# A change to a kernel

A Trainium2 kernel in Tile. Each change is traced through the code before it is run; then its result is given, and at the end why.

## The inputs

From the reference program:

~~~python
D_MODEL = 1024
BATCH = 1
SEQ = 1024
DEPTH = 2
N_MIXERS = 2
CONV_EXPAND = 2
CONV_WIDTH = D_MODEL * CONV_EXPAND
CONV_K = 3
HEAD_DIM = 64
HEADS_PER_GROUP = D_MODEL // HEAD_DIM
DILATED_GROUPS = ((128, 1), (512, 4), (2048, 16))
N_GROUPS = len(DILATED_GROUPS)
ATTN_WIDTH = HEADS_PER_GROUP * HEAD_DIM
QKV_COLS = N_GROUPS * 3 * ATTN_WIDTH
BLOCK = 128
N_BUCKETS = 32
MAX_DISTANCE = 2048
EPS = 1e-6
N_CONV_LAYERS = (DEPTH + 1) // 2
N_ATTN_LAYERS = DEPTH // 2
kernel_name = "hybrid_shortconv_dilated_attn_trunk"
_drawn_inputs = setup_inputs
def setup_inputs(seed: int = 0) -> dict:
    key = jax.random.key(seed)
    ks = jax.random.split(key, 12)
    f32 = jnp.float32
    nc, na = N_CONV_LAYERS, N_ATTN_LAYERS
    x = jax.random.normal(ks[0], (BATCH, SEQ, D_MODEL), f32)
    conv_norm = 1.0 + 0.1 * jax.random.normal(ks[1], (nc, D_MODEL), f32)
    conv_w_in = jax.random.normal(ks[2], (nc, D_MODEL, 4 * CONV_WIDTH), f32) * D_MODEL ** -0.5
    conv_w = jax.random.normal(ks[3], (nc, CONV_K, CONV_WIDTH), f32) * CONV_K ** -0.5
    conv_w_out = jax.random.normal(ks[4], (nc, CONV_WIDTH, D_MODEL), f32) * CONV_WIDTH ** -0.5
    attn_norm = 1.0 + 0.1 * jax.random.normal(ks[5], (na, D_MODEL), f32)
    attn_w_in = jax.random.normal(ks[6], (na, D_MODEL, QKV_COLS + ATTN_WIDTH), f32) * D_MODEL ** -0.5
    attn_q_gain = 1.0 + 0.1 * jax.random.normal(ks[7], (na, N_GROUPS, HEAD_DIM), f32)
    attn_k_gain = 1.0 + 0.1 * jax.random.normal(ks[8], (na, N_GROUPS, HEAD_DIM), f32)
    attn_w_out = jax.random.normal(ks[9], (na, ATTN_WIDTH, D_MODEL), f32) * ATTN_WIDTH ** -0.5
    rel_bias = 0.5 * jax.random.normal(ks[10], (N_BUCKETS, N_GROUPS * HEADS_PER_GROUP), f32)
    return {"x": x, "conv_norm": conv_norm, "conv_w_in": conv_w_in, "conv_w": conv_w,
            "conv_w_out": conv_w_out, "attn_norm": attn_norm, "attn_w_in": attn_w_in,
            "attn_q_gain": attn_q_gain, "attn_k_gain": attn_k_gain, "attn_w_out": attn_w_out,
            "rel_bias": rel_bias}
def setup_inputs(seed=0):
    import zlib
    import numpy as np
    out = dict(_drawn_inputs(seed))
    spreads = {}
    factors = {'attn_norm': 4.017, 'attn_q_gain': 8.0, 'attn_k_gain': 8.0}
    for name, (base, spread) in spreads.items():
        noise = np.random.default_rng([zlib.crc32(name.encode()), seed]).standard_normal(out[name].shape)
        drawn = base * np.exp(spread * noise) if base else spread * noise
        out[name] = __import__('jax').numpy.asarray(drawn.astype(out[name].dtype))
    for name, factor in factors.items():
        out[name] = (out[name] * factor).astype(out[name].dtype)
    return out
~~~

## The kernel

This version passes the check below. Parts that the changes do not touch are left out, as marked.

~~~python
import math
from contextlib import ExitStack
import numpy as np
import concourse.bass as bass
import concourse.tile as tile
from concourse import mybir
from concourse._compat import with_exitstack
F32 = mybir.dt.float32
F32R = mybir.dt.float32r
I32 = mybir.dt.int32
AF = mybir.ActivationFunctionType
OP = mybir.AluOpType
AX = mybir.AxisListType
PSUM = bass.MemoryType.PSUM
DRAM = bass.MemoryType.DRAM
P = 128
D = 1024
S = 1024
KT = D // P
HALF = 512
# ... lines 21 to 24 left out
HP = H // 2
G = 3
# ... lines 27 to 29 left out
def trunk(ctx: ExitStack, tc: tile.TileContext, a, out):
    nc = tc.nc
    consts = ctx.enter_context(tc.tile_pool(name="consts", bufs=1))
    dram = ctx.enter_context(tc.tile_pool(name="dram", bufs=1, space=DRAM))
# ... lines 34 to 36 left out
    def const(name, shape):
        t = consts.tile(shape, F32, name=name)
        later.append((t, name))
# ... lines 40 to 43 left out
    def raw_row(src):
        raw = wp.tile([P, 1024], F32, name="wraw", tag="wraw", bufs=2)
        nc.sync.dma_start(raw, src)
        return raw
    def rsqrt(pool, src, n, name, y=None):
        if y is None:
# ... lines 50 to 59 left out
    ident = const("ident", [P, P])
# ... lines 61 to 63 left out
    gain = const("gain", [P, G, 2])
# ... lines 65 to 72 left out
    sqacc = consts.tile([P, S], F32, name="sqacc")
# ... lines 74 to 76 left out
    def stats(hf, pool, tmp):
        h4 = slice(4 * hf, 4 * hf + 4)
        ps = pool.tile([P, HALF], F32, name="st", tag="st")
        mean_square(tmp, sqacc, ps, 4, lambda t, j: t[:, hf * HALF + j * P:hf * HALF + (j + 1) * P])
        nc.vector.tensor_scalar(ms2[:, h4], ps[:, :4], 1.0 / D, EPS, op0=OP.mult, op1=OP.add)
        rsqrt(tmp, ms2[:, h4], 4, "rt", rtok[:, h4])
    def spread(hf, src, pool):
        cs = slice(hf * HALF, hf * HALF + HALF)
        pb = pool.tile([P, HALF], F32, name="st", tag="st")
        for j in range(4):
            b = hf * 4 + j
            nc.tensor.transpose(pb[:, j * P:(j + 1) * P], src[:, b:b + 1].to_broadcast([P, P]), ident)
        if src is rtok:
            nc.scalar.activation(R1[:, cs], pb, AF.Copy)
        else:
            mt = ftile()
            mc = mt.rearrange("p (c q) -> p c q", q=32)
            nc.vector.transpose(mc, pb.rearrange("p (c q) -> p c q", q=32))
            nc.vector.tensor_scalar(er2[:, hf * 16:(hf + 1) * 16], mc[:, :, 0], 8.0 * EPS, None, op0=OP.mult)
    R1 = sqacc
    x1d = dram.tile([KT, P, S], F32, name="x1d")
    vecd = dram.tile([G, H, 512], F32, name="vecd")
    sk0 = dram.tile([H, P * 385], F32, name="sk0")
    sk1 = dram.tile([H, P * 385], F32, name="sk1")
    sk2 = dram.tile([H, P * 257], F32, name="sk2")
    qkd = dram.tile([HP, G, 2, P, S], F32, name="qkd")
    vd = dram.tile([HP, G, 2, P, HALF], F32, name="vd")
    zd = dram.tile([HP, P, S], F32, name="zd")
    nld = dram.tile([HP, S, 2, 4], F32, name="nld")
    fd = dram.tile([HP, G, 2, S], F32, name="fd")
    ydc = dram.tile([2, NE, P, HALF], F32, name="ydc")
    def half(hf):
        return slice(hf * HALF, hf * HALF + HALF)
    def blk(t, g, b):
        if g == 0:
# ... lines 112 to 118 stand in the diff
            tc.tile_pool(name="pp", bufs=3, space=PSUM) as pp, tc.tile_pool(name="cps", bufs=4, space=PSUM) as cps, tc.tile_pool(name="cst", bufs=1, space=PSUM) as cst:
        R2 = sqacc
        B, X = {}, {}
        def block(slot):
            pool = sle if slot in "ef" else sl
            return pool.tile([P, 4, 2, HALF], F32R, name="blk" + slot, tag="blk" + slot)
        def ftile():
            t = fp.tile([P, HALF], F32, name="f", tag="f", bufs=12)
            return t
        def gtile():
            t = cp.tile([P, HALF], F32, name="g", tag="g", bufs=3)
            return t
        def raw_w(src, parts=1):
            t = wq.tile([P, 1024], F32, name="wr", tag="wr", bufs=2)
            for c in range(parts):
                cs = slice(c * 1024 // parts, (c + 1) * 1024 // parts)
                nc.sync.dma_start(t[:, cs], src[:, cs])
            return t
        def split_w(src):
            t = wq.tile([P, 2, HALF], F32R, name="ws", tag="ws", bufs=8)
            nc.scalar.activation(t[:, 0], src, AF.Copy)
            nc.vector.tensor_tensor(t[:, 1], src, t[:, 0].bitcast(F32), op=OP.subtract)
            return t
        def load_x(hf):
            for kt in range(KT):
                xt = X[hf, kt] = ftile()
                if kt % 4 == 0:
                    B[kt // 4, hf] = block("abfg"[2 * hf + kt // 4])
                nc.sync.dma_start(xt, a["x"][hf, kt])
                if hf == kt == 0:
                    r0 = raw_w(a["conv_w_in"][0, 0], 2)
                hi, lo = (B[kt // 4, hf][:, kt % 4, i] for i in range(2))
                nc.scalar.activation(hi, xt, AF.Copy, scale=g1[:, kt:kt + 1])
                nc.vector.scalar_tensor_tensor(lo, xt, g1[:, kt:kt + 1], hi.bitcast(F32), op0=OP.mult,
# ... lines 153 to 155 left out
                if hf == 0 and kt == 1:
                    W[0].append(split_w(r0[:, HALF:]))
                if hf == 1:
                    square(0, kt)
        def square(hf, kt):
            cs = slice(hf * HALF, hf * HALF + HALF)
            xt = X[hf, kt]
            if kt == 0:
                nc.scalar.activation(sqacc[:, cs], xt, AF.Square)
            else:
                nc.scalar.activation(xt, xt, AF.Square)
                nc.vector.tensor_tensor(sqacc[:, cs], sqacc[:, cs], xt, op=OP.add)
        def mixed(T):
# ... lines 169 to 178 left out
            for i in range(4):
# ... lines 180 to 188 left out
                fourth.append(a21)
# ... lines 190 to 194 left out
        def row_stats(hf):
            cs = slice(hf * HALF, hf * HALF + HALF)
# ... lines 197 to 201 left out
        def row_spread(hf):
            cs = slice(hf * HALF, hf * HALF + HALF)
            rt = rts[hf]
            pb = cst.tile([P, HALF], F32, name="st", tag="st")
            for j in range(4):
                nc.tensor.transpose(pb[:, j * P:(j + 1) * P], rt[:, j:j + 1].to_broadcast([P, P]), ident)
            nc.scalar.activation(R[:, cs], pb, AF.Copy)
            nc.scalar.activation(R2[:, cs], R[:, cs], AF.Square)
# ... lines 210 to 222 left out
        def skew(v, h0):
            sk, w = ((sk0, 384), (sk1, 384), (sk2, 256))[v]
            tc.keep_in_program_order(
                nc.gpsimd.dma_start(sk[h0:h0 + 4].rearrange("h (i m) -> i h m", m=w + 1)[:, :, :w],
                                    vecd[v, h0:h0 + 4][None, :, :w].to_broadcast([P, 4, w])))
        def prepare(s1_, s2_):
            w = {}
            r1, r2 = raw_w(s1_, 2), raw_w(s2_, 2)
            lo_, up_ = slice(0, HALF), slice(HALF, 1024)
# ... lines 232 to 253 left out
        def product(ps, w, b, new, end):
            for k in range(4):
                ws = slice(k * P, k * P + P)
# ... lines 257 to 268 left out
        def strassen(sources, pair, between, made):
# ... lines 270 to 272 left out
            for n in range(len(sources)):
                now = pair(n, w[n])
                nxt = prepare(*sources[n + 1]) if n + 1 < len(sources) else iter(())
                for at, (name, who) in enumerate(((1, now), (2, now), (4, last), (6, now), (5, now), (3, last), (7, now))):
                    if who is not None:
# ... lines 278 to 280 left out
                    if got is not None and len(w) == n + 1:
                        w.append(got)
# ... lines 283 to 285 left out
        with tc.tile_pool(name="rp", bufs=1, side="right") as rp, tc.tile_pool(name="cp", bufs=2, side="right") as cp, \
                tc.manual_schedule(engines={mybir.EngineType.PE}):
            R = rp.tile([P, S], F32, name="R")
            rel = cp.tile([33, G * H], F32, name="rel", tag="rel", bufs=1)
            VB, US, TS, SZ = {}, {}, {}, {}
            def vb_of(e):
                if e not in VB:
                    VB[e] = cp.tile([P, 2 + S], F32, name="vb", tag="vb")
                    nc.gpsimd.memset(VB[e][:, 0:2], 0.0)
                return VB[e]
            def gate_z(e, hf, z):
                nc.scalar.activation(z, z, AF.Silu)
                nc.gpsimd.tensor_tensor(z, z, R[:, half(hf)], op=OP.mult)
                SZ[e, hf] = z
            def taps(e, hf):
                t = gtile()
                o, vb = hf * HALF, VB[e]
                nc.scalar.activation(t, vb[:, o:o + HALF], AF.Copy, scale=cw[:, e, 0:1])
                nc.vector.scalar_tensor_tensor(t, vb[:, o + 1:o + 1 + HALF], cw[:, e, 1:2], t, op0=OP.mult, op1=OP.add)
                nc.vector.scalar_tensor_tensor(t, vb[:, o + 2:o + 2 + HALF], cw[:, e, 2:3], t, op0=OP.mult, op1=OP.add)
# ... lines 306 to 312 left out
            def products(k, hf, pool=cps):
                ps = pool.tile([P, HALF], F32, name="pp", tag="pp")
                for kt in range(KT):
                    w, b = W[k][kt // 4], B[kt // 4, hf]
                    ws = slice(kt % 4 * P, kt % 4 * P + P)
# ... lines 318 to 321 left out
            def evac(e, k, hf, ps):
                cs = half(hf)
                if k == 0:
                    US[e, hf] = ftile()
                    nc.vector.tensor_tensor(US[e, hf], ps, R2[:, cs], op=OP.mult)
                elif k == 1:
                    nc.vector.tensor_tensor(vb_of(e)[:, 2 + hf * HALF:2 + hf * HALF + HALF], ps, US[e, hf], op=OP.mult)
                elif k == 2:
                    z = ftile()
                    nc.vector.tensor_tensor(z, ps, R[:, cs], op=OP.mult)
# ... lines 332 to 374 left out
            def pair(n, w):
# ... lines 376 to 381 left out
                def p2():
# ... lines 383 to 385 left out
                    if pr == 0:
                        nc.gpsimd.tensor_tensor(c11, c11, R2[:, half(0)], op=OP.mult)
                        US[e, 0] = c11
                    else:
                        nc.gpsimd.tensor_tensor(c11, c11, R[:, half(0)], op=OP.mult)
# ... lines 391 to 407 left out
                def p3():
                    product(v["z"], w[3], B[1, 1], False, True)
                    c12 = added(v["z"], v["u2"])
                    if pr == 0:
                        nc.gpsimd.tensor_tensor(c12, c12, R2[:, half(1)], op=OP.mult)
                        nc.vector.tensor_tensor(vb_of(e)[:, 2 + HALF:2 + S], v["c22"], c12, op=OP.mult)
                        taps(e, 1)
                    else:
                        nc.gpsimd.tensor_tensor(c12, c12, R[:, half(1)], op=OP.mult)
# ... lines 417 to 432 left out
        with tc.tile_pool(name="ev", bufs=1, side="right", reuse_waits="tile") as ev, tc.tile_pool(name="xb", bufs=1, side="right", reuse_waits="tile") as xb, \
                tc.tile_pool(name="sm", bufs=2, side="right", reuse_waits="tile") as sm, \
# ... lines 435 to 438 left out
            def parts_of(dst, i, src, scale=None):
                hi, lo = dst[:, i, 0], dst[:, i, 1]
                if scale is None:
                    nc.scalar.activation(hi, src, AF.Copy)
                    nc.vector.tensor_tensor(lo, src, hi.bitcast(F32), op=OP.subtract)
                else:
                    nc.scalar.activation(hi, src, AF.Copy, scale=scale)
                    nc.vector.scalar_tensor_tensor(lo, src, scale, hi.bitcast(F32), op0=OP.mult, op1=OP.subtract)
# ... lines 447 to 455 left out
            def x1_tile(hf, kt):
                t = ftile()
                nc.sync.dma_start(t, x1d[kt, :, half(hf)])
# ... lines 459 to 461 left out
            def chunk(hf, dt, q):
# ... lines 463 to 465 left out
                for k in range(4):
                    ws = slice(k * P, k * P + P)
# ... lines 468 to 470 left out
            def row(hf, dt):
                cs = half(hf)
# ... lines 473 to 476 left out
                nc.gpsimd.dma_start(x1d[dt, :, cs], x1)
# ... lines 478 to 497 left out
                if dt == 0:
                    nc.scalar.activation(sqacc[:, cs], x1, AF.Square)
                else:
                    sq = ftile()
                    nc.scalar.activation(sq, x1, AF.Square)
                    nc.gpsimd.tensor_tensor(sqacc[:, cs], sqacc[:, cs], sq, op=OP.add)
# ... lines 504 to 516 left out
            for hf in range(2):
                for dt in order[:2]:
                    WO[dt, 1] = out_w(dt, 1)
                for q in range(4):
                    for dt in order[:2]:
                        chunk(hf, dt, q)
                for n, dt in enumerate(order):
                    if n > 1:
                        for c in range(2):
                            WO[dt, c] = out_w(dt, c)
                        if hf == 0 and n == KT - 1:
                            next_half(0)
                        for q in range(4):
                            chunk(hf, dt, q)
                            if hf == 0 and n == KT - 1 and q < 3:
                                next_half(q + 1)
                    row(hf, dt)
                    if hf == 1 and n == 2:
                        stats(0, cst, sm)
                    elif hf == 1 and n == 3:
                        spread(0, rtok, cst)
                    elif hf == 1 and n == 4:
                        spread(0, ms2, cst)
            units = [(hp, g) for hp in range(HP) for g in range(G)]
            pairs = []
            for m in range(12):
                pairs += [("qk",) + units[2 * m], ("qk",) + units[2 * m + 1]]
                pairs += [("z", 2 * (m // 3 - 1))] if m in (3, 6) else []
                pairs += [("v", 2 * m)]
            pairs += [("z", 4), ("z", 6)]
            def sources(p):
                if p[0] == "qk":
                    return [a["wqk"][p[1], p[2], i] for i in range(2)]
                if p[0] == "v":
# ... lines 551 to 565 stand in the diff
                kind = p[0]
                v, u = {}, {}
                def got(col, hf, t, ps=None):
                    cs = half(hf)
                    if kind == "qk":
                        if ps is not None:
                            t = copied(ps)
                        u[col, hf] = t
                        if "st" not in u:
                            u["st"] = sm.tile([P, 2, 32], F32, name="st", tag="st")
                        sq = ftile()
                        nc.scalar.activation(sq, t, AF.Square)
                        nc.vector.tensor_reduce(out=u["st"][:, col, hf * 16:(hf + 1) * 16],
                                                in_=sq.rearrange("p (c q) -> p c q", q=32), op=OP.add, axis=AX.X,
# ... lines 580 to 589 stand in the diff
                            nc.vector.tensor_tensor(t, ps, R1[:, cs], op=OP.mult)
                        else:
                            nc.gpsimd.tensor_tensor(t, t, R1[:, cs], op=OP.mult)
                        nc.scalar.activation(t, t, AF.Silu)
                        nc.gpsimd.dma_start(zd[p[1] + col, :, cs], t)
                def norm():
                    pst = cst.tile([P, HALF], F32, name="st", tag="st")
                    nc.tensor.matmul(pst[:, :64], swap, u["st"].rearrange("p w c -> p (w c)"), start=True, stop=True)
                    ag = sm.tile([P, 2, 32], F32, name="ag", tag="ag", bufs=1)
                    nc.vector.scalar_tensor_tensor(ag, pst[:, :64].rearrange("p (w c) -> p w c", w=2), 8.0 / 64,
# ... lines 600 to 607 stand in the diff
                            rb = ftile()
# ... lines 609 to 622 stand in the diff
                    if q:
                        pv = cps.tile([P, 4, P], F32, name="pp", tag="pp")
                    else:
                        pv = cst.tile([P, 4, P], F32, name="st", tag="st")
                    for i in range(4):
                        nc.tensor.transpose(pv[:, i], blk(vt, g, 4 * q + i), ident)
                    o = ftile()
                    if q:
                        nc.vector.tensor_copy(o, pv.rearrange("p a b -> p (a b)"))
                    else:
                        nc.scalar.activation(o, pv.rearrange("p a b -> p (a b)"), AF.Copy)
                    nc.gpsimd.dma_start(vd[hp, g, q], o)
                if kind == "qk":
                    due[n + 2, 0] = [norm]
                elif kind == "v":
                    for i in range(4):
                        due[n + 2, i + 1] = [lambda i=i: turn(i // 2, i % 2)]
                def p1():
                    v["x"] = pp.tile([P, HALF], F32, name="pp", tag="pp")
                    product(v["x"], w[1], B[0, 0], True, True)
                    v["m1"] = copied(v["x"])
                def p2():
                    z = cps.tile([P, HALF], F32, name="pp", tag="pp")
                    product(z, w[2], B[1, 0], True, True)
                    got(0, 0, added(z, v["m1"]))
                def p6():
                    product(v["x"], w[6], T[2], False, True)
                    v["u2"] = copied(v["x"])
                def p5():
                    v["z"] = cps.tile([P, HALF], F32, name="pp", tag="pp")
                    product(v["z"], w[5], T[1], True, True)
                def p7():
                    product(v["x"], w[7], T[3], False, True)
                    got(1, 1, added(v["z"], copied(v["x"])))
# ... lines 657 to 696 left out
    wp = ctx.enter_context(tc.tile_pool(name="wp", bufs=4, reuse_waits="tile"))
    with tc.tile_pool(name="sp", bufs=1, space=PSUM) as sp, tc.tile_pool(name="ptp", bufs=2, space=PSUM) as ptp, \
# ... lines 699 to 701 left out
            tc.tile_pool(name="sm", bufs=2, reuse_waits="tile") as sm, \
            tc.manual_schedule(engines={getattr(mybir.EngineType, e)
                                        for e in ("PE", "DVE", "Activation", "Pool", "SP")}):
        def parts_tile():
            t = ap.tile([P, 2, S], F32R, name="y2", tag="y2", bufs=7)
            return t
        QK, VS, SZ, y2, part = {}, {}, {}, {}, {}
        acc = [ap.tile([P, S], F32, name="acc", tag=f"acc{dt}", bufs=1) for dt in range(KT)]
        def loads(hp, g):
            QK[hp, g] = [ap.tile([P, S], F32, name="qk", tag="qk", bufs=6) for _ in range(2)]
            for i in range(2):
                nc.sync.dma_start(QK[hp, g][i], qkd[hp, g, i])
            if g == 2:
                SZ[hp] = ap.tile([P, S], F32, name="sz", tag="sz", bufs=2)
                nc.sync.dma_start(SZ[hp], zd[hp])
        def load_v(hp, g):
            VS[hp, g] = ap.tile([P, 8, P], F32, name="V", tag="V", bufs=3)
            for q in range(2):
                nc.sync.dma_start(VS[hp, g][:, 4 * q:4 * q + 4].rearrange("p a b -> p (a b)"), vd[hp, g, q])
        banks = [sp.tile([P, 4, P], F32, name="ps", tag=f"ps{i}") for i in range(3)]
        for t in banks:
            nc.vector.memset(t, 0.0)
        turns = [0]
        def scores():
            turns[0] += 1
            return banks[turns[0] % 3]
        O = {}
        flip = [0]
        def copy(dst, src, s):
            flip[0] += 1
            if s == 0 and flip[0] % 4 == 1:
                nc.vector.tensor_copy(dst, src)
            else:
                nc.scalar.activation(dst, src, AF.Copy)
        def attention(hp, g):
            u = {}
# ... lines 738 to 749 stand in the diff
                u["nl"] = sm.tile([P, 8, 4], F32, name="nl", tag="nl", bufs=3)
            def nml(j, s):
                return u["nl"][:, j, s:s + 1], u["nl"][:, j, 2 + s:3 + s]
            def make(js, first):
                c, xs, pts = [], [], []
                def A():
                    if first:
                        begin()
# ... lines 758 to 766 stand in the diff
                        for s, hs in enumerate((lo, up)):
                            out_ = ps[s][:, x0:x0 + nk].rearrange("p a b -> p (a b)")
                            if alone:
                                nc.tensor.matmul(out_, q[hs, b * P:(b + 1) * P], k[hs, kv], start=True, stop=True)
                        if not alone:
                            for h in range(2):
                                for s, hs in enumerate((lo, up)):
                                    nc.tensor.matmul(ps[s][64 * h:64 * h + 64, x0:x0 + 2].rearrange("p a b -> p (a b)")
                                                     [:, 64 * h:64 * h + 192],
# ... lines 776 to 789 stand in the diff
                def B():
                    n = len(c)
                    for s in range(2):
                        pt = ptp.tile([P, 4, P], F32, name="pt", tag="pt")
                        for i in range(n):
                            nc.tensor.transpose(pt[:, i], xs[s][:, c[i][0]], ident)
                        pts.append(ap.tile([P, 4, P], F32, name="pts", tag="pts", bufs=6))
                        copy(pts[s][:, :n], pt[:, :n], s)
                def C():
                    for q in ((0, 1) if g == 2 else (js[0] // 4,)):
                        if js[0] == 0 or (g < 2 and js[0] == 4):
# ... lines 801 to 812 stand in the diff
                            nc.tensor.matmul(po[:, j % 4], V[:, vb, hs], pts[s][:, i], start=f, stop=l)
                    if js[-1] == 7 or (g < 2 and js[-1] == 3):
                        for q in ((0, 1) if g == 2 else (js[0] // 4,)):
                            finish(q)
                return [A, B, C]
# ... lines 818 to 828 stand in the diff
                    for n in range(2):
                        nc.gpsimd.dma_start(nld[hp, :, 1].rearrange("(n s c) e -> n s c e", n=2, c=4)[n],
                                            u["nl"][:, 4 * n:4 * n + 4])
            def weights():
                ml = u["ml"]
                nm = u["nl"][:, :, 0:2]
                f = sm.tile([P, 8, 3, 2], F32, name="f", tag="f", bufs=1)
                mx = sm.tile([P, 8, 1, 2], F32, name="mx", tag="mx", bufs=1)
                nc.vector.tensor_tensor(mx[:, :, 0], ml[:, :, 0, 0:2], ml[:, :, 1, 0:2], op=OP.min)
                nc.vector.tensor_tensor(mx[:, :, 0], mx[:, :, 0], nm, op=OP.min)
                nc.vector.tensor_tensor(f[:, :, 0:2], mx.to_broadcast([P, 8, 2, 2]), ml[:, :, :, 0:2], op=OP.subtract)
                nc.vector.tensor_tensor(f[:, :, 2], mx[:, :, 0], nm, op=OP.subtract)
                nc.scalar.activation(f, f, AF.Exp)
                u["f"] = f, mx
            def shares():
                ml = u["ml"]
                L = u["nl"][:, :, 2:4]
                f, mx = u["f"]
                den = sm.tile([P, 8, 3, 2], F32, name="den", tag="den", bufs=1)
                fo = u["fo"] = sm.tile([P, 3, 2, 8], F32, name="fo", tag="fo", bufs=1)
                nc.vector.tensor_tensor(den[:, :, 0:2], f[:, :, 0:2], ml[:, :, :, 2:4], op=OP.mult)
                nc.vector.tensor_tensor(den[:, :, 2], f[:, :, 2], L, op=OP.mult)
                nc.vector.tensor_tensor(den[:, :, 0], den[:, :, 0], den[:, :, 1], op=OP.add)
                nc.vector.tensor_tensor(mx[:, :, 0], den[:, :, 0], den[:, :, 2], op=OP.add)
# ... lines 853 to 859 stand in the diff
                    nc.gpsimd.dma_start(fb[hs], fd[hp, w, s][None, :].to_broadcast([64, S]))
            def scale(w):
                nc.vector.tensor_tensor(O[hp, w], O[hp, w], u["fb", w], op=OP.mult)
            def add(w):
                nc.gpsimd.tensor_tensor(O[hp, 1], O[hp, 1], O[hp, w], op=OP.add)
            def gate():
                nc.vector.tensor_tensor(SZ[hp], O[hp, 1], SZ[hp], op=OP.mult)
            def high():
                y2[hp] = parts_tile()
                nc.scalar.activation(y2[hp][:, 0], SZ[hp], AF.Copy)
            def low():
                nc.vector.tensor_tensor(y2[hp][:, 1], SZ[hp], y2[hp][:, 0].bitcast(F32), op=OP.subtract)
            def wide():
                for w in (2, 1, 0):
                    t = u["wide", w] = ap.tile([P, S], F32, name="qk", tag="qk", bufs=6)
                    t = t.rearrange("p (r s d) -> p r s d", r=8, s=2)
                    src = u["fo"][:, w].rearrange("p s r -> p r s")[:, :, :, None].to_broadcast([P, 8, 2, 64])
                    if w == 1:
                        nc.scalar.activation(t, src, AF.Copy)
# ... lines 879 to 890 stand in the diff
                    for w in (2, 1, 0):
                        nc.vector.tensor_tensor(O[hp, w][:, h], O[hp, w][:, h], u["fb", w], op=OP.mult)
                elif i == 1:
                    for w in (2, 0):
                        nc.vector.tensor_tensor(O[hp, 1][:, h], O[hp, 1][:, h], O[hp, w][:, h], op=OP.add)
                    nc.vector.tensor_tensor(z, O[hp, 1][:, h], z, op=OP.mult)
                    if hf == 0:
                        y2[hp] = [ap.tile([P, S], F32R, name="qk", tag="qk", bufs=6) for _ in range(2)]
                    nc.scalar.activation(y2[hp][0][:, h], z, AF.Copy)
                else:
# ... lines 901 to 907 stand in the diff
            end = steps[-1]
            end.setdefault(0 if g == 2 else 1, []).append(store)
            if g == 2:
                if hp == HP - 1:
                    steps[-2][3] = steps[-2].pop(LC)
                    end[3] = end.pop(LC)
                    todo = [(2, shares), (2, wide), (3, lambda: spread_last(0)), (3, lambda: last(0, 0)),
                            (3, lambda: last(0, 1))]
                    ending.update(turn=end.pop(LB)[0], weights=weights, spread=spread_last, last=last)
                else:
                    todo = [(LB, weights), (3, shares), (3, store_shares), (3, lambda: spread(2)),
                            (3, lambda: spread(1)), (3, lambda: spread(0)), (8, lambda: scale(2)),
                            (9, lambda: scale(1)), (9, lambda: add(2)), (10, lambda: scale(0)),
                            (10, lambda: add(0)), (12, gate), (12, high), (13, low)]
                for lag, f in todo:
                    end.setdefault(lag, []).append(f)
            return steps, prefetch
        LB, LC = 2, 4
        LD = 13
        W, ending = {}, {}
        def dense(ps, kts, dt, hf, first, last):
            ws, cs = slice(dt * P, dt * P + P), half(hf)
            for kt in kts:
                whi, wlo = W[kt][:, 0], W[kt][:, 1]
                hi, lo = y2[kt] if kt == HP - 1 else (y2[kt][:, 0], y2[kt][:, 1])
                nc.tensor.matmul(ps, whi[:, ws], hi[:, cs], start=first and kt == kts[0], stop=False)
                nc.tensor.matmul(ps, whi[:, ws], lo[:, cs], start=False, stop=False)
                nc.tensor.matmul(ps, wlo[:, ws], hi[:, cs], start=False, stop=last and kt == kts[-1])
        raws = {}
        def fetch(kt):
            raws[kt] = raw_row(a["wo"][kt])
        def split(kt):
            W[kt] = parts_tile()
# ... lines 941 to 943 left out
        def residual(dt, hf):
            nc.sync.dma_start(acc[dt][:, half(hf)], x1d[dt, :, half(hf)])
        def bank(name):
            if name in ("pd", "po"):
                return (pp1 if name == "pd" else opp).tile([P, HALF], F32, name=name, tag=name)
            t = scores() if name == "ps" else ptp.tile([P, 4, P], F32, name=name, tag=name)
            return t.rearrange("p a b -> p (a b)")
        sums = []
        def some(kts, dt, hf, name):
            ps = bank(name)
            dense(ps, kts, dt, hf, True, True)
            sums.append((ps, acc[dt][:, half(hf)]))
# ... lines 956 to 959 left out
        steps, at = [], {}
        for un in units:
# ... lines 962 to 967 left out
        tiles = [(dt, hf) for hf in range(2) for dt in range(KT)]
        def when(k, f, *x):
            begins.setdefault(k, []).append(lambda: f(*x))
        for un, (k, prefetch) in at.items():
            when(max(0, k - 2), load_v, *un)
        for i, (dt, hf) in enumerate(tiles):
            when(6 + 2 * i, residual, dt, hf)
        for r in range(3):
            k0 = at[2 * r + 2, 0][0] + LD
            k = k0
            for i, (dt, hf) in enumerate(tiles):
# ... lines 979 to 981 left out
                if i >= 14:
                    name = "po"
                extra.setdefault(k, []).append(lambda r=r, dt=dt, hf=hf, name=name:
# ... lines 985 to 1004 left out
                f()
            k += 1
        def close(ps, dt, hf):
            x = acc[dt][:, half(hf)]
            nc.vector.tensor_tensor(x, ps, x, op=OP.add)
            nc.sync.dma_start(out[dt, :, half(hf)], x)
        last = ending["last"]
        add_sums()
        first = [(dt, hf, bank(name)) for (dt, hf), name in zip(tiles, ("pt", "pt", "po", "po", "pd"))]
        for dt, hf, ps in first:
            dense(ps, (6,), dt, hf, True, False)
        ending["spread"](1)
        last(1, 0)
        last(0, 2)
        for dt, hf, ps in first:
            dense(ps, (7,), dt, hf, False, True)
        last(1, 1)
        for dt, hf, ps in first[:2]:
            close(ps, dt, hf)
        last(1, 2)
        for dt, hf, ps in first[2:]:
            close(ps, dt, hf)
        for i, (dt, hf) in enumerate(tiles[5:]):
            ps = bank(("ps", "ps", "ps", "pt", "pt", "po", "po", "pd", "ps", "ps", "ps")[i])
            dense(ps, (6, 7), dt, hf, True, True)
            close(ps, dt, hf)
def t5_bucket(dist):
    d = np.maximum(dist, 1).astype(np.float32)
    large = 16 + (np.log(d / np.float32(16)) / np.float32(math.log(2048 / 16)) * np.float32(16)).astype(np.int32)
    return np.where(dist < 16, dist, np.minimum(large, 31))
def onehots():
    oh = np.zeros((G, 33, 512), np.float32)
    m = np.arange(512)
    n = 127 - m
# ... lines 1039 to 1045 stand in the diff
    return oh
def blocks(w, kt, n):
    k, c = w.shape
    return np.ascontiguousarray(w.reshape(k // (kt * P), kt, P, c // n, n).transpose(3, 0, 2, 1, 4)
                                .reshape(c // n, k // (kt * P), P, kt * n))
def kernel(x, conv_norm, conv_w_in, conv_w, conv_w_out, attn_norm, attn_w_in, attn_q_gain, attn_k_gain, attn_w_out,
           rel_bias):
    import concourse.bacc as bacc
    from concourse.bass_utils import run_bass_kernel_spmd
    f = np.ascontiguousarray
    xT = np.asarray(x)[0].T
    wi = np.asarray(conv_w_in)[0].reshape(D, 4, NE, P)
    aw = np.asarray(attn_w_in)[0]
    qkv = aw[:, :G * 3 * D].reshape(D, G, 3, D)
    sw = np.zeros((P, P), np.float32)
    for p in range(P):
        sw[p, (p // 64) * 64 + p % 32] = 1.0
        sw[p, (p // 64) * 64 + 32 + p % 32] = 1.0
    arrays = {
        "x": f(xT.reshape(KT, P, 2, HALF).transpose(2, 0, 1, 3)),
        "conv_norm": f(np.asarray(conv_norm)[0].reshape(KT, P).T),
        "attn_norm": f(np.asarray(attn_norm)[0].reshape(KT, P).T),
        "conv_w_in": f(wi[:, [2, 1, 3, 0]].reshape(KT, P, 4, NE, P).transpose(3, 2, 1, 0, 4).reshape(NE, 4, P, D)),
        "conv_w": f(np.asarray(conv_w)[0].reshape(3, NE, P).transpose(2, 1, 0)),
        "conv_w_out": blocks(np.asarray(conv_w_out)[0], 8, P),
        "wqk": f(qkv[:, :, 0:2].reshape(KT, P, G, 2, HP, P).transpose(4, 2, 3, 1, 0, 5).reshape(HP, G, 2, P, D)),
        "wv": f(qkv[:, :, 2].reshape(KT, P, G, HP, P).transpose(3, 2, 1, 0, 4).reshape(HP, G, P, D)),
        "wz": blocks(aw[:, G * 3 * D:], 8, P)[:, 0],
        "wo": f(np.asarray(attn_w_out)[0].reshape(KT, P, D)),
        "gain": f(np.tile(np.stack([np.asarray(attn_q_gain)[0], np.asarray(attn_k_gain)[0]], 1), (1, 1, 2))
                  .transpose(2, 0, 1)),
        "rel_bias": f(np.asarray(rel_bias)),
        "onehot": onehots(),
        "ident": np.eye(P, dtype=np.float32),
# ... lines 1080 to 1084 left out
    o = nc.dram_tensor("out_x", (KT, P, S), F32, kind="ExternalOutput").ap()
# ... lines 1086 to 1088 left out
    return f(r.results[0]["out_x"].reshape(D, S).T).reshape(1, S, D)
~~~

## The check

Each version is built for the chip and then run in the instruction-level simulator with its race detector on. The run must end, and the outputs must be finite and agree with the reference within bounds. A version can fail by a data race, a semaphore race, a deadlock, NaN or inf, wrong values, a read of memory that it has not written, or a refusal by the build. The simulator fills memory that was never written with NaN and refuses most reads of bytes that still belong to an earlier tile. Tile gives a tile its slot at its first write; tiles of one tag take their slots in the order in which the code first writes them, while other ready work may be reordered; a deadlock over slots is found when the kernel is built. The race detector takes semaphore waits and drains, with what follows from them, as order. Queue order serves between TensorE's matmuls and transposes, except in the row-tile case below; on another engine it does not order a compute instruction's write after an earlier compute instruction's read, whatever the distance. It also counts as data races, when nothing orders them, two engines on one PSUM bank and 32-partition quadrant, reads included; two matmuls from different row tiles of one tiling mode into one bank and quadrant; and two Pool instructions in which different Q7 cores both read or both write the same 16 partitions, the cores being counted from each operand's start partition. A wait on an engine's compute instruction covers its earlier compute instructions. Most reads of SBUF or PSUM bytes last written under another tensor's name are refused, padding included.

## Change 1, to the kernel above

~~~diff
--- before.py
+++ after.py
@@ -112,7 +112,7 @@
             return t[:, b * P:(b + 1) * P]
         if g == 1:
             return t.rearrange("p (n s c) -> p c n s", n=2, c=4)[:, b // 2, b % 2]
-        return t.rearrange("p (i r) -> p r i", r=8)[:, b]
+        return t[:, b * P:(b + 1) * P]
     with tc.tile_pool(name="wq", bufs=1) as wq, tc.tile_pool(name="sle", bufs=1) as sle, \
             tc.tile_pool(name="sl", bufs=1) as sl, \
             tc.tile_pool(name="fp", bufs=1, side="right") as fp, \
@@ -551,15 +551,12 @@
                     return [a["wv"][units[p[1] + i]] for i in range(2)]
                 return [a["wz"][p[1] + i] for i in range(2)]
             space = {}
-            outs = [0]
             def spare():
                 if not space:
                     space["t"] = block("c").rearrange("p a b c -> p (a b c)").bitcast(F32)
                 return space["t"]
-            def out_tile():
-                outs[0] += 1
-                o = 2 * S + outs[0] % 4 * HALF
-                return spare()[:, o:o + HALF]
+            def out_tile(which):
+                return spare()[:, 2 * S + which * S:3 * S + which * S]
             due = {}
             def pair(n, w):
                 p = pairs[n]
@@ -580,10 +577,12 @@
                                                 apply_transpose=True)
                     elif kind == "v":
                         vt = spare()[:, col * S + hf * HALF:col * S + hf * HALF + HALF]
-                        if ps is not None:
-                            nc.vector.tensor_tensor(vt, ps, R1[:, cs], op=OP.mult)
-                        else:
-                            nc.gpsimd.tensor_tensor(vt, t, R1[:, cs], op=OP.mult)
+                        eng, t, r = (nc.vector, ps, R1[:, cs]) if ps is not None else (nc.gpsimd, t, R1[:, cs])
+                        if units[p[1] + col][1] == 2:
+                            vt = spare()[:, col * S:col * S + S].rearrange("p (r x i) -> p i x r", r=4, x=4)
+                            vt = vt[:, hf * 32:hf * 32 + 32]
+                            t, r = (y.rearrange("p (i x r) -> p i x r", x=4, r=4) for y in (t, r))
+                        eng.tensor_tensor(vt, t, r, op=OP.mult)
                     else:
                         if ps is not None:
                             t = ftile()
@@ -600,8 +599,6 @@
                                                    er2[:, None, :].to_broadcast([P, 2, 32]), op0=OP.mult, op1=OP.add)
                     ri = rsqrt(sm, ag.rearrange("p w c -> p (w c)"), 64, "ri")
                     hp, g = p[1:]
-                    c = (1, 4, 8)[g]
-                    m = HALF // c
                     for hf in range(2):
                         for which in range(2):
                             raw = u[which, hf]
@@ -609,14 +606,19 @@
                             nc.vector.transpose(rb.rearrange("p (c q) -> p c q", q=32),
                                                 ri[:, which * 32 + hf * 16:which * 32 + (hf + 1) * 16, None]
                                                 .to_broadcast([P, 16, 32]))
-                            o = out_tile()
-                            nc.vector.scalar_tensor_tensor(o.rearrange("p (c s) -> p s c", c=c),
-                                                           raw.rearrange("p (s c) -> p s c", c=c),
-                                                           gain[:, g, which:which + 1],
-                                                           rb.rearrange("p (s c) -> p s c", c=c),
+                            o = out_tile(which)
+                            if g == 2:
+                                o = o.rearrange("p (c i) -> p i c", c=16)[:, hf * 32:hf * 32 + 32]
+                                raw, rb = (y.rearrange("p (i c) -> p i c", c=16) for y in (raw, rb))
+                            else:
+                                c = (1, 4)[g]
+                                m = HALF // c
+                                o = o.rearrange("p (c s) -> p s c", c=c)[:, hf * m:hf * m + m]
+                                raw, rb = (y.rearrange("p (s c) -> p s c", c=c) for y in (raw, rb))
+                            nc.vector.scalar_tensor_tensor(o, raw, gain[:, g, which:which + 1], rb,
                                                            op0=OP.mult, op1=OP.mult)
-                            nc.gpsimd.dma_start(qkd[hp, g, which].rearrange("p (c s) -> p c s", c=c)
-                                                [:, :, hf * m:(hf + 1) * m], o.rearrange("p (c s) -> p c s", c=c))
+                    for which in range(2):
+                        nc.gpsimd.dma_start(qkd[hp, g, which], out_tile(which))
                 def turn(col, q):
                     hp, g = units[p[1] + col]
                     vt = spare()[:, col * S:col * S + S]
@@ -738,12 +740,15 @@
             lo, up = slice(0, 64), slice(64, 128)
             def prefetch():
                 bt = []
-                n = 128 if g == 2 else 256
                 sk, w = ((sk0, 384), (sk1, 384), (sk2, 256))[g]
                 for s in range(2):
                     b0 = ap.tile([P, 256], F32, name="bt", tag="bt", bufs=6)
-                    nc.sync.dma_start(b0[:, :n], sk[2 * hp + s, 127:127 + P * w]
-                                        .rearrange("(i m) -> i m", m=w)[:, :n])
+                    rows = sk[2 * hp + s, 127:127 + P * w].rearrange("(i m) -> i m", m=w)
+                    if g == 2:
+                        for hs in (lo, up):
+                            nc.sync.dma_start(b0[hs, :64], rows[:64, :64])
+                    else:
+                        nc.sync.dma_start(b0, rows[:, :256])
                     bt.append(b0)
                 u["bt"] = bt
             def begin():
@@ -758,9 +763,19 @@
                     q, k = QK[hp, g]
                     ps = [scores() for _ in range(2)]
                     todo = []
-                    for n, j in enumerate(js):
-                        alone = g == 2 or (j == 0 if g == 0 else j < 4)
-                        x0, nk = (n if g == 2 else 2 * n), 1 if alone else 2
+                    flat = [t.rearrange("p a b -> p (a b)") for t in ps]
+                    for n, j in enumerate(js) if g == 2 else ():
+                        for h in range(2):
+                            cols = slice((8 * h + j) * 64, (8 * h + j) * 64 + 64)
+                            for s, hs in enumerate((lo, up)):
+                                nc.tensor.matmul(flat[s][64 * h:64 * h + 64, n * 64:n * 64 + 64], q[hs, cols],
+                                                 k[hs, cols], start=True, stop=True)
+                        todo.append((slice(n * 64, n * 64 + 64), j, slice(0, 64)))
+                        if n % 2 == 0:
+                            c.append((n // 2, j, 2 * j, True, True))
+                    for n, j in enumerate(js) if g < 2 else ():
+                        alone = j == 0 if g == 0 else j < 4
+                        x0, nk = 2 * n, 1 if alone else 2
                         b = 2 * (j % 4) + j // 4 if g == 1 else j
                         vb = [b] if alone else [b - 1, b]
                         kv = slice(vb[0] * P, (b + 1) * P)
@@ -776,14 +791,14 @@
                                                      q[hs, b * P + 64 * h:b * P + 64 * h + 64],
                                                      k[hs, kv.start + 64 * h:kv.start + 64 * h + 192],
                                                      start=True, stop=True)
-                        todo.append((x0, nk, j, slice(0 if nk == 2 or g == 2 else 128, 256 if nk == 2 or g < 2 else 128)))
+                        todo.append((slice(x0 * P, (x0 + nk) * P), j, slice(0 if nk == 2 else 128, 256)))
                         c.extend((x0 + i, j, vb[i], i == 0, i == nk - 1) for i in range(nk))
                     for s in range(2):
                         xs.append(ap.tile([P, 4, P], F32, name="xs", tag="xs", bufs=6))
-                        for x0, nk, j, bs in todo:
+                        for cols, j, bs in todo:
                             nm, L = nml(j, s)
-                            x = xs[s][:, x0:x0 + nk].rearrange("p a b -> p (a b)")
-                            nc.vector.tensor_tensor_reduce(out=x, in0=ps[s][:, x0:x0 + nk].rearrange("p a b -> p (a b)"),
+                            x = xs[s].rearrange("p a b -> p (a b)")[:, cols]
+                            nc.vector.tensor_tensor_reduce(out=x, in0=flat[s][:, cols],
                                                            in1=u["bt"][s][:, bs], op0=OP.add, op1=OP.min, scale=-1.0,
                                                            scalar=3e38, accum_out=nm)
                             nc.scalar.activation(x, x, AF.Exp, bias=nm, scale=-1.0, accum_out=L)
@@ -801,12 +816,14 @@
                             u["po", q] = opp.tile([P, HALF], F32, name="po", tag="po")
                     V = VS[hp, g]
                     for i, (x, j, vb, f, l) in enumerate(c):
-                        for s, hs in enumerate((lo, up)):
-                            if g == 2:
-                                for q in range(2):
-                                    nc.tensor.matmul(u["po", q][hs].rearrange("p (i r) -> p r i", r=8)[:, j],
-                                                     V[:, vb, hs], pts[s][:, i, q * 64:q * 64 + 64], start=f, stop=l)
-                                continue
+                        for a in range(2) if g == 2 else ():
+                            for s, hs in enumerate((lo, up)):
+                                for h in range(2):
+                                    rows = slice(64 * h, 64 * h + 64)
+                                    nc.tensor.matmul(u["po", h][hs, (vb + a) * 64:(vb + a) * 64 + 64],
+                                                     V[rows, vb + a, hs], pts[s][rows, i, 64 * a:64 * a + 64],
+                                                     start=True, stop=True)
+                        for s, hs in enumerate((lo, up)) if g < 2 else ():
                             po = u["po", j // 4][hs]
                             po = po.rearrange("p (s c) -> p c s", c=4) if g == 1 else \
                                 po.rearrange("p (b t) -> p b t", b=4)
@@ -818,11 +835,16 @@
             def finish(q):
                 if q == 0:
                     O[hp, g] = ap.tile([P, S], F32, name="o", tag="o", bufs=5)
-                nc.vector.tensor_copy(O[hp, g][:, half(q)], u["po", q])
+                if g == 2:
+                    nc.vector.tensor_copy(O[hp, g].rearrange("p (i a h r) -> p h r a i", a=2, h=2, r=4)[:, q],
+                                          u["po", q].rearrange("p (r a i) -> p r a i", r=4, a=2))
+                else:
+                    nc.vector.tensor_copy(O[hp, g][:, half(q)], u["po", q])
             def store():
                 if g == 2:
                     u["ml"] = sm.tile([P, 8, 2, 4], F32, name="ml", tag="ml", bufs=1)
-                    nc.gpsimd.dma_start(u["ml"], nld[hp].rearrange("(i r) g e -> i r g e", r=8))
+                    for a, hs in enumerate((lo, up)):
+                        nc.gpsimd.dma_start(u["ml"][hs], nld[hp].rearrange("(i a r) g e -> a i r g e", a=2, r=8)[a])
                 elif g == 0:
                     nc.gpsimd.dma_start(nld[hp, :, 0].rearrange("(b t) e -> t b e", b=8), u["nl"])
                 else:
@@ -853,7 +875,8 @@
                 nc.vector.reciprocal(mx, mx)
                 nc.vector.tensor_tensor(fo.rearrange("p w s r -> p r w s"), f, mx.to_broadcast([P, 8, 3, 2]), op=OP.mult)
             def store_shares():
-                nc.gpsimd.dma_start(fd[hp].rearrange("w s (i r) -> i w s r", r=8), u["fo"])
+                for a, hs in enumerate((lo, up)):
+                    nc.gpsimd.dma_start(fd[hp].rearrange("w s (i a r) -> a i w s r", a=2, r=8)[a], u["fo"][hs])
             def spread(w):
                 fb = u["fb", w] = fbp.tile([P, S], F32, name="fb", tag="fb") if w else sqacc
                 for s, hs in enumerate((lo, up)):
@@ -879,12 +902,13 @@
                     else:
                         nc.vector.tensor_copy(t, src)
             def spread_last(hf):
-                hs = slice(64 * hf, 64 * hf + 64)
                 for w in (2, 1, 0):
                     fb = u["fb", w] = scores().rearrange("p a b -> p (a b)")
                     for r in range(8):
-                        nc.tensor.transpose(fb.rearrange("p (i r) -> p r i", r=8)[:, r],
-                                            u["wide", w][hs, r * P:r * P + P], ident[hs, hs])
+                        for a in range(2):
+                            hs = slice(64 * a + 32 * hf, 64 * a + 32 * hf + 32)
+                            nc.tensor.transpose(fb.rearrange("p (i a r) -> p a r i", a=2, r=8)[:, a, r],
+                                                u["wide", w][hs, r * P:r * P + P], ident[hs, hs])
             def last(hf, i):
                 h, z = half(hf), SZ[hp][:, half(hf)]
                 if i == 0:
@@ -901,7 +925,7 @@
                     nc.vector.tensor_tensor(y2[hp][1][:, h], z, y2[hp][0][:, h].bitcast(F32), op=OP.subtract)
             steps = []
             for q in range(2):
-                for js in ([[4 * q, 4 * q + 1, 4 * q + 2, 4 * q + 3]] if g == 2 else
+                for js in ([[2 * q, 2 * q + 4, 2 * q + 1, 2 * q + 5]] if g == 2 else
                            [[4 * q, 4 * q + 1], [4 * q + 2, 4 * q + 3]]):
                     st = make(js, not steps)
                     steps.append({lag: [f] for lag, f in zip((0, LB, LC), st)})
@@ -1039,7 +1063,7 @@
     for v, (step, dil, ok) in enumerate([
             (255 - m, 1, m < 383),
             (255 - m, 4, m < 383),
-            (n // 2, 16, (m < 255) & (n % 2 == 0))]):
+            (n, 16, m < 255)]):
         ok = ok & (step >= 0) & (step <= 128)
         row = np.where(ok, t5_bucket(np.clip(step, 0, 128) * dil), 32)
         oh[v, row, m] = 1.0
~~~

### Trace

1. The hunks, in order.
   - `blk`: group 2 now takes contiguous 128-column blocks.
   - `out_tile(which)`: two S-wide regions of block "c" replace four rotating HALF regions.
   - `got`, kind "v": group 2 is written in (r x i) order into `vt`.
   - `norm`: c becomes 16 for group 2, with one full-row DMA to `qkd` per `which`.
   - `prefetch`: the group 2 bias is 64x64, loaded twice, into partitions 0-63 and 64-127.
   - `A`: group 2 scores are 64x64 matmuls into the `ps` banks; `todo` now carries column slices.
   - `C`: K=64 products go into `u["po", h]`.
   - `finish`, `store`, `store_shares`: new token permutations.
   - `spread_last`: K=32 transposes, with `a` as the inner loop, into `fb`.
   - `steps`: `js` is [0,4,1,5] then [2,6,3,7].
   - `onehots`: group 2 uses step n.

2. Does the spare block hold everything? It is [P,4,2,512], so 4096 floats. `vt` uses 0..2047 (col 0 and col 1). `out_tile(0)` is 2048..3071 and `out_tile(1)` is 3072..4095. It fits exactly. The next `norm` overwrites the regions after the DMA reads them; both are accesses of one tile, so the generated dependencies order them. No further slot is requested.

3. Is the q/k layout right? For group 2, `o` viewed "(c i) -> i c" with c=16 has i=64, and half hf writes i from 32hf to 32hf+31. `raw` as "(i c)" is [32,16]. Token 16i+c therefore lands at column 64c+i. For groups 0 and 1, m is 512 or 128 and the slice `hf * m:hf * m + m` of the S-wide view gives the columns of the old DMA. Both halves are written before each DMA. This closes.

4. Is V consistent? Column 256r+64x+i holds token 16i+4x+r. Block b=2r+y has x=2y in its first 64 columns and x=2y+1 in the rest, so after `turn` partition half a' of block 2r+y is class 8y+4a'+r. The operands have three free dimensions, as in the existing write to `fo.rearrange("p w s r -> p r w s")`. Pool touches only SBUF here: `vt`, the copied `t` and `R1`.

5. Scores. At q=0, n=0 gives j=0 at columns 0-63, n=1 gives j=4 at 64-127, n=2 gives j=1 and n=3 gives j=5, ending at 255. Row half h holds class 8h+j. Entries of `c` are (0,0,0) and (1,1,2); at q=1 they are (0,2,4) and (1,3,6). `B` transposes blocks 0 and 1, all 256 columns of which were written. Bank `ps[s]` takes only the row tile of `hs` for s, so the two row tiles stay in separate banks. Each matmul has start and stop set and nothing accumulates, so clearing the bits does no harm.

6. Bias. `rows[i,m]` is flat 127+256i+m = 257i+(127+m-i), that is, vec[127+m-i], index 64..190 for i,m below 64. All of these are below 256 and written by `skew`. `n` is i-m, and the bucket distance is 16(i-m), which is right for two tokens of one class. The reads use `slice(0, 64)` on all 128 partitions, and both halves are loaded.

7. `C`. After the transpose, partition half h holds keys of class offset 4h, and columns 64a hold queries of offset 8a. `V[rows, vb + a, hs]` with vb=2j is class 8a+4h+j, which matches. The output is po h, columns (2j+a)*64. Do the row tiles share a bank? Row tile 64h writes only `u["po", h]`, and each po tile is a whole bank, so no. `finish` maps (r a i) to token 16i+8a+4h+r, which agrees. Allocation occurs at js[0]==0 and finishing at js[-1]==7, both met once.

8. Statistics. `nl[64h+i, j]` is token 16i+8h+j. `store` loads `ml` by (i a r) with r=8 and `store_shares` writes `fd` by the same map, covering all 128 partitions and all 1024 tokens. These agree. The loop name `a` is local to each of `C`, `store`, `store_shares` and `spread_last`, none of which reads the input dictionary in its printed lines.

9. `spread_last`, called for the last head pair. The new body:
   `for a in range(2):` / `hs = slice(64 * a + 32 * hf, 64 * a + 32 * hf + 32)` / `nc.tensor.transpose(fb.rearrange("p (i a r) -> p a r i", a=2, r=8)[:, a, r], u["wide", w][hs, r * P:r * P + P], ident[hs, hs])`.
   The values: `fb` is 512 columns, so i=32; element (a,r,i) is token 16i+8a+r within the half, and the source partition is 64a+32hf+i. The permutation is correct.
   The array: for hf=0, r=0, a=0 the operands start at partition 0 with K=32; for a=1 they start at partition 64 with K=32. The Trainium skill on TensorE says the row position follows where the SBUF operands start, in 32-row strips, so these are row tiles 0 and 64 of one 32-row tiling mode. A transpose is itself a matmul in transpose mode.

10. Question: do both write one bank and quadrant? `fb` is one `scores()` bank, and each output covers all 128 partitions at 32 columns of stride 16. Both write the same bank in all four quadrants, at disjoint columns. Disjoint columns do not help: the Trainium skill's PSUM page says two TensorE writes from different row tiles of one mode into one bank and quadrant raise a collision, and that software must order them.
   Is there an order between them? Only PE queue order, which the check does not accept across row tiles, and the language gives two TensorE instructions in one bank nothing more than that. No wait sits between a=0 and a=1: both read the finished `wide` tile and `ident`, and no other engine touches `fb` between them.
   The trips: r=0 alternates 0,64; r=3 again 0,64; r=7 again 0,64, for w=2,1,0. For hf=1 the tiles are 32 and 96. The old code used `hs = slice(64 * hf, 64 * hf + 64)`, a single row tile for the whole bank, with DVE reading that bank before hf=1 wrote it. The new inner loop loses that property.

11. Later uses of the banks: the `dense` calls have K=128, so they have no row tiles, and they follow the DVE reads. Nothing further arises there.

12. Weighing: the layouts, biases and statistics agree by steps 3 to 8, so wrong values are not expected. The fault at step 10 is in straight-line code that runs on every schedule: 16 transposes per bank alternate between two row tiles with no wait. The forecast is a data race in PSUM, in `spread_last`. The remaining doubt is whether the detector assigns a 32-row transpose its row tile as it does a plain matmul.

Verdict before the run: it fails with a data race (chance of passing: 10 in 100).

### Result

The version failed with a data race.

~~~text
PsumBankConflict: PSUM bank conflict (core 0): PE WRITE(ps_13329) and the earlier PE WRITE(ps_13329) both use PSUM bank 1, partitions 0-31, and nothing orders them: the earlier instruction is PE instruction #9248 and engine PE is only synchronized with PE instructions through #9203. PSUM collision: two Tensor Engine matmuls from different row tiles (stationary operands at SBUF partitions 0 and 64, tiling mode 32x128) write the same PSUM bank quadrant (partitions 0-127 and 0-127) without ordering. The PE array runs different row tiles of one tiling mode concurrently; on trn2 this is NRT error 1004 (PSUM_COLLISION) at 4 or more fp32 columns per matmul and silently wrong sums at 1-2 columns.
Prior Instruction I-17750 :  PE Matmult wait:S[DVE_49]>=2328 out=[dt.float32@ps_13329_set:[[512, 128], [16, 32]]] in=[dt.float32@ident_67_set:[[128, 32], [1, 32]], dt.float32@qk_17710_set:[[1024, 32], [1, 128]]] start_tensor_calc=True stop_tensor_calc=True is_transpose=True tile_size=(32, 128) tile_position=(0, 0) 
Current Instruction I-17751 :  PE Matmult out=[dt.float32@ps_13329_set+8:[[512, 128], [16, 32]]] in=[dt.float32@ident_67_set+8256:[[128, 32], [1, 32]], dt.float32@qk_17710_set+65536:[[1024, 32], [1, 128]]] start_tensor_calc=True stop_tensor_calc=True is_transpose=True tile_size=(32, 128) tile_position=(64, 0) 
~~~

## Trying a fix

Step 10 found this. The message's partitions 0 and 64, tiling mode 32x128, are a=0 and a=1 of `spread_last(0)`, and the output offset 8 is a=1. Both write ps_13329 unordered. A full-height K=128 product leaves no row tiles; `C` and `A` already keep one per bank.

~~~diff
--- before.py
+++ after.py
@@ -908,6 +908,7 @@
                         for a in range(2):
                             hs = slice(64 * a + 32 * hf, 64 * a + 32 * hf + 32)
-                            nc.tensor.transpose(fb.rearrange("p (i a r) -> p a r i", a=2, r=8)[:, a, r],
-                                                u["wide", w][hs, r * P:r * P + P], ident[hs, hs])
+                            nc.tensor.matmul(fb.rearrange("p (i a r) -> p a r i", a=2, r=8)[:, a, r],
+                                             u["wide", w][:, r * P:r * P + P], ident[:, hs],
+                                             start=True, stop=True)
             def last(hf, i):
                 h, z = half(hf), SZ[hp][:, half(hf)]
~~~

Every product now contracts all 128 partitions, so queue order suffices within a bank. The 32 columns `ident[:, hs]` pick the same source partitions, and the other rows add zero because `wide` is fully written and should be finite. Each column is written once, so `start=True` loses nothing. No tile is added. The remaining risks are a value error reached only at the end and a small rounding difference between matmul and transpose, both judged slight. Chance of passing: 90 in 100.

The patched version passed the check.

The pass confirms that a product over all 128 partitions closes the conflict and that the selected identity columns still give values within bounds; the patched version was not run on a chip. It cures the fault and adds no wait. It gives up transpose mode and the 32-row tiles, and keeps the token order of the change. Giving each `a` its own bank would need more than the three banks that `scores()` rotates, since `fb` already takes one for each `w`.

## Why change 1 failed

The Trainium skill's PSUM page decides the case: different row tiles may not write one bank and quadrant at the same time, and software must order them. Before the change, each call of `spread_last` sliced `64 * hf` to `64 * hf + 64`, so one bank saw one row tile. A chip would be harmed as well: that page reports error 1004 at four or more fp32 columns, and each transpose here writes 32. This kernel on a chip: not run.

The trace in hindsight. The forecast was right. Steps 9 and 10 decided it: the operand starts give the row positions, `scores()` gives one bank, and no wait stands between neighbours. The doubt left in step 12, whether a 32-row transpose gets a row tile like a plain matmul, is settled, since the message prints `is_transpose=True` beside a tile size and position. The layout findings of steps 3 to 8 fit the patched version, which keeps those lines and passes. No second fault showed.

To carry over. When a change splits a TensorE transpose or matmul into pieces with fewer than 128 contraction rows, list each piece's start partition and PSUM bank; pieces from different row tiles of one tiling mode in one bank and quadrant need a wait or an explicit drain between them, even at disjoint columns.
